# A change to a kernel

A Trainium2 kernel in raw Bass. Each change is traced through the code before it is run; then its result is given, and at the end why.

## The inputs

From the reference program:

~~~python
D_MODEL = 1024
BATCH = 1
SEQ = 512
DEPTH = 1
DEC_BATCH = 1
DEC_SEQ = 1024
PAST_LEN = 128
HEAD_DIM = 64
N_Q_A = 8
N_KV_A = 2
GROUP_A = N_Q_A // N_KV_A
N_HEADS_B = 8
WIDTH_A = N_Q_A * HEAD_DIM
WIDTH_B = N_HEADS_B * HEAD_DIM
MIX_WIDTH = WIDTH_A + WIDTH_B
KV_WIDTH_A = N_KV_A * HEAD_DIM
IN_PROJ_WIDTH = WIDTH_A + 2 * KV_WIDTH_A + 3 * WIDTH_B
Q_BLOCK = 128
GRID_W = 64
ROPE_AXIS_DIM = HEAD_DIM // 2
ROPE_THETA = 10000.0
NA_KH = 8
NA_KW = 16
D_FF = 2816
CONV_W = 3
PLE_DIM = 256
EPS = 1e-6
kernel_name = "hymba_gqa_natten_convffn_ple_encoder"
_drawn_inputs = setup_inputs
def setup_inputs(seed: int = 0) -> dict:
    key = jax.random.key(seed)
    ks = jax.random.split(key, 24)
    f32 = jnp.float32
    def nrm(k, shape, scale):
        return jax.random.normal(k, shape, f32) * scale
    def gain(k, shape):
        return 1.0 + 0.05 * jax.random.normal(k, shape, f32)
    return {
        "x_prompt": nrm(ks[0], (BATCH, SEQ, D_MODEL), 1.0),
        "x_sample": nrm(ks[1], (DEC_BATCH, DEC_SEQ, D_MODEL), 1.0),
        "p_prompt": nrm(ks[2], (DEPTH, BATCH, SEQ, PLE_DIM), 1.0),
        "p_sample": nrm(ks[3], (DEPTH, DEC_BATCH, DEC_SEQ, PLE_DIM), 1.0),
        "attn_norm": gain(ks[4], (DEPTH, D_MODEL)),
        "w_in": nrm(ks[5], (DEPTH, D_MODEL, IN_PROJ_WIDTH), D_MODEL ** -0.5),
        "q_norm_a": gain(ks[6], (DEPTH, HEAD_DIM)),
        "k_norm_a": gain(ks[7], (DEPTH, HEAD_DIM)),
        "rpb_b": nrm(ks[8], (DEPTH, N_HEADS_B, 2 * NA_KH - 1, 2 * NA_KW - 1), 0.1),
        "out_norm_a": gain(ks[9], (DEPTH, WIDTH_A)),
        "out_norm_b": gain(ks[10], (DEPTH, WIDTH_B)),
        "w_out": nrm(ks[11], (DEPTH, MIX_WIDTH, D_MODEL), MIX_WIDTH ** -0.5),
        "ffn_norm": gain(ks[12], (DEPTH, D_MODEL)),
        "w_up": nrm(ks[13], (DEPTH, D_MODEL, 2 * D_FF), D_MODEL ** -0.5),
        "conv_w": nrm(ks[14], (DEPTH, CONV_W, 2 * D_FF), CONV_W ** -0.5),
        "conv_b": nrm(ks[15], (DEPTH, 2 * D_FF), 0.02),
        "w_down": nrm(ks[16], (DEPTH, D_FF, D_MODEL), D_FF ** -0.5),
        "ple_norm": gain(ks[17], (DEPTH, D_MODEL)),
        "w_ple_gate": nrm(ks[18], (DEPTH, D_MODEL, D_MODEL), D_MODEL ** -0.5),
        "w_ple": nrm(ks[19], (DEPTH, PLE_DIM, D_MODEL), PLE_DIM ** -0.5),
        "final_norm": gain(ks[20], (D_MODEL,)),
    }
def setup_inputs(seed=0):
    import zlib
    import numpy as np
    out = dict(_drawn_inputs(seed))
    spreads = {}
    factors = {'conv_b': 4.965, 'ple_norm': 21.724}
    for name, (base, spread) in spreads.items():
        noise = np.random.default_rng([zlib.crc32(name.encode()), seed]).standard_normal(out[name].shape)
        drawn = base * np.exp(spread * noise) if base else spread * noise
        out[name] = __import__('jax').numpy.asarray(drawn.astype(out[name].dtype))
    for name, factor in factors.items():
        out[name] = (out[name] * factor).astype(out[name].dtype)
    return out
~~~

## The kernel

This version passes the check below. Parts that the changes do not touch are left out, as marked.

~~~python
from contextlib import ExitStack
import numpy as np
import concourse.bass as bass
from concourse import mybir
F32 = mybir.dt.float32
F32R = mybir.dt.float32r
ALU = mybir.AluOpType
ACT = mybir.ActivationFunctionType
AXX = mybir.AxisListType.X
P = 128
D = 1024
KT = D // P
TP, TS = 512, 1024
T = TP + TS
GT = 512
G = T // GT
DH = 64
NPAIR_A, NPAIR_B = 4, 4
# ... lines 19 to 23 left out
GRID = 64
NA_KH, NA_KW = 8, 16
RPB_R, RPB_C = 2 * NA_KH - 1, 2 * NA_KW - 1
NEG = 2.0 ** 100
QSCALE = 1.0 / np.sqrt(DH)
N_IN = 18
# ... lines 30 to 38 left out
NA_TILES = 5
ITEMS = 24
# ... lines 41 to 44 left out
NA_ROWS, NA_COLS, VROWS = 8, 16, 4
NA_WIDE = P // VROWS
NA_LEFT = [min(max(NA_COLS * t - NA_KW // 2, 0), GRID - NA_WIDE) for t in range(GRID // NA_COLS)]
BLOCK_KEYS = VROWS * GRID
VBLOCKS = T // BLOCK_KEYS
KEY_BLOCKS = [(0, 2), (2, 3), (3, 3)]
TAB_BLOCK0 = [1, 1, 0]
TAB_ROWS, TAB_COLS = 4 * VROWS, NA_WIDE + NA_COLS
RPB_PADDED = (NA_ROWS + TAB_ROWS - 1, NA_COLS + TAB_COLS - 1)
# ... lines 54 to 56 left out
    _, g, t, _ = item(m)
    if kind == "A":
        return (0, TP) if g == 0 else (TP, TS)
    block, n = KEY_BLOCKS[g]
# ... lines 61 to 63 left out
V_FIRST = ITEMS - 1
def build(nc, a):
    ctx = ExitStack()
    with ctx:
        def sem(name):
            return ctx.enter_context(nc.semaphore(name))
        base = ((nc.sbuf_base + 31) // 32) * 32
        KB = 1024
# ... lines 72 to 85 left out
        tok_std = c("tok_std", [24])
        tok_r = c("tok_r", [24])
# ... lines 88 to 91 left out
        ident = c("ident", [P])
# ... lines 93 to 100 left out
        NH = c("NH", [KT, T], F32R)
        NL = c("NL", [KT, T], F32R)
        WH = c("WH", [2, D], F32R)
        WL = c("WL", [2, D], F32R)
        raw = c("raw", [2, D])
# ... lines 106 to 108 left out
        H = c("H", [KT, T])
        X0 = c.at
        END = nc.sbuf_usable_end
        def over(name, t, shape, dt=F32R, plus=0):
            return nc.alloc_sbuf_tensor_at(name, [P] + list(shape), dt, offset=t + plus)
# ... lines 114 to 133 left out
        obh = c("obh", [T], F32R)
# ... lines 135 to 140 stand in the diff
        QA0, KHA0, KLA0 = (c(name, [T]) for name in ("QA0", "KHA0", "KLA0"))
# ... lines 142 to 145 left out
        VA = [nc.alloc_sbuf_tensor_at(f"VA{s}", [P, T // P, DH], F32, offset=value_home + 3 * KB * s) for s in range(2)]
        c = Region(value_home + 12 * KB)
        probs_home = c.at
# ... lines 149 to 155 stand in the diff
        PR = c("PR", [2, 3 * P])
# ... lines 157 to 160 left out
        vraw = c("vraw", [T])
# ... lines 162 to 172 left out
        to = c("to", [2, 2, GT])
# ... lines 174 to 181 left out
        AH = c("AH", [4, GT], F32R)
# ... lines 183 to 188 left out
        RING = [RB[:, 0], RB[:, 1], RB[:, 2], RB[:, 3], EX[:, 2], EX[:, 3]]
# ... lines 190 to 204 left out
        ps = ctx.enter_context(nc.psum_tensor("ps", [P, 8, GT], F32))
        def flat(t):
            return t.rearrange("p a b -> p (a b)")
        def at_least(eng, s, v):
            if not isinstance(v, int) or v > 0:
                eng.wait_ge(s, v)
        def cols(g, n=GT):
            return slice(g * n, (g + 1) * n)
        c_ld = sem("c_ld")
        w_ld = [sem("w_ld0"), sem("w_ld1")]
        w_sc = sem("w_sc")
        w_hi = sem("w_hi")
        w_lo = sem("w_lo")
        w_done = sem("w_done")
# ... lines 219 to 227 left out
        def load_weight(sp, n, slot, wait=True, row=None):
# ... lines 229 to 241 left out
        def split_hi(act, n, slot, scaled, more=0):
# ... lines 243 to 252 left out
        def three_pass(out, wh, wl, xh, xl, first, last, onto=False):
            nc.tensor.matmul(out, wh, xh, start=first, stop=False, skip_group_check=onto)
            nc.tensor.matmul(out, wh, xl, start=False, stop=False, skip_group_check=onto)
            return nc.tensor.matmul(out, wl, xh, start=False, stop=last, skip_group_check=onto)
        def project(out, slot, g, ks=range(KT), first=True, last=True):
# ... lines 258 to 261 left out
        st_mm, st_std, st_r, st_bc, st_ok = (sem(f"st_{x}") for x in ("mm", "std", "r", "bc", "ok"))
# ... lines 263 to 271 left out
            mm.then_inc(st_mm, 1)
# ... lines 273 to 281 stand in the diff
                pe.wait_ge(st_ok, free)
            for j in range(4):
                col = tok_r[:, 4 * b + j:4 * b + j + 1].to_broadcast([P, P])
                mm = nc.tensor.transpose(ps[:, bank, cols(j, P)], col, ident[:, :])
            mm.then_inc(st_bc, 1)
# ... lines 287 to 290 left out
        x_sq, x_acc, x_hi, x_lo = (sem(f"x_{x}") for x in ("sq", "acc", "hi", "lo"))
        p_rdy = sem("p_rdy")
        a_ev, b_ev = sem("a_ev"), sem("b_ev")
        q_sq, q_low, q_mean, q_std, q_rec, q_n, q_part, q_fin, blk_ok = (
            sem(f"q_{x}") for x in ("sq", "low", "mean", "std", "rec", "n", "part", "fin", "blk"))
        q_cos = sem("q_cos")
# ... lines 297 to 312 stand in the diff
                 ("ones_half", ones_half), ("final_g", final_g), ("convw", convw), ("convb", convb)]
        def group_ready(eng, n, g):
            if g == 2:
                eng.wait_ge(w_done, n + 1)
            elif isinstance(n, int) and n < 2:
                eng.wait_ge(p_rdy, 2 * g + n + 1)
# ... lines 319 to 325 left out
        def first_part_ready(eng, by_part, whole, n, k):
            if k == KT - 1:
                eng.wait_ge(whole, n + 1)
# ... lines 329 to 334 stand in the diff
                at_least(sp, x_sq, KT * (g - 1) + k + 1)
# ... lines 336 to 345 left out
            def store_plain(i, slot):
                row = ROW[i, slot]
                if PART[i, slot] == "v":
                    sp.wait_ge(HALF_EV[slot], 3 * (i + 1))
                    nc.sync.dma_start(a["qkv"][row], (ob if slot else oa)[:]).then_inc(HALF_ST[slot], 16)
                else:
# ... lines 352 to 358 stand in the diff
                    if is_key:
                        nc.sync.dma_start(a["qkl"][row], low[:].bitcast(F32)).then_inc(HALF_ST[slot], 16)
            def store_head(i):
# ... lines 362 to 372 stand in the diff
                    store_head(i - 1)
                store_plain(i, 1)
                if i == 2:
                    sp.wait_ge(x_sq, KT * G)
                    sp.wait_ge(x_acc, (POOLED - 1) * G)
                    nc.sync.dma_start(mask_in[:], a["in_na_mask"]).then_inc(mk_ld, 16)
# ... lines 379 to 381 left out
                if i == NA_TILES + 1:
                    sp.wait_ge(mk_st, 16)
                    sp.wait_ge(st_h, 32 * NA_TILES)
                    sp.wait_ge(q_mean, 3 * NA_TILES)
                    sp.wait_ge(q_fin, 3 * NA_TILES)
                    sp.wait_ge(x_lo, KT * G)
# ... lines 388 to 394 stand in the diff
            pool.sem_inc(w_sc, 2)
# ... lines 396 to 423 left out
        def s1_tensor(pe):
            SUMBANK, ROWBANK = 6, 7
            def sums(g):
                pe.wait_ge(x_acc, (POOLED - 1) * (g + 1))
                pe.wait_ge(x_sq, KT * (g + 1))
                for j in range(4):
                    out = ps[:, SUMBANK, j:j + 1]
                    nc.tensor.matmul(out, accx[:, g % 2, cols(j, P)], ones_d[:, 0:1], start=True, stop=False)
                    nc.tensor.matmul(out, sq_direct[g][:, 0, cols(j, P)], ones_d[:, 0:1], start=False, stop=False)
# ... lines 433 to 439 stand in the diff
            def main(i, g, second):
                n = i * 2 + second
                if g == 0:
                    pe.wait_ge(w_lo, n + 1)
                at_least(pe, b_ev if second else a_ev, (i - 1) * 3 + g + 1)
                signal_group(project(ps[:, 3 * second + g, :], second, g), g)
# ... lines 446 to 450 left out
            def first_body():
# ... lines 452 to 476 left out
                mm.then_inc(w_done, 1)
                sums(2)
# ... lines 479 to 484 stand in the diff
                main(i, 1, 0)
                mean(i - 1, 1)
                main(i, 2, 0)
# ... lines 488 to 490 left out
                main(i, 2, 1)
            first_body()
            body(1)
# ... lines 494 to 503 stand in the diff
                nc.scalar.dma_start(raw[:, n, :], a["w"][n]).then_inc(w_ld[n], 16)
            for name, t in SMALL:
                nc.scalar.dma_start(plain_view(t), a[name]).then_inc(c_ld, 16)
            act.wait_ge(begun, 1)
            nc.scalar.activation(warm[:], warm[:], ACT.Copy).then_inc(begun, 1)
# ... lines 509 to 541 left out
            def high_plain(i, slot):
# ... lines 543 to 545 left out
                for g in range(G):
                    act.wait_ge(HALF_EV[slot], 3 * i + g + 1)
                    nc.scalar.activation((obh if slot else oah)[:, cols(g)], (ob if slot else oa)[:, cols(g)], ACT.Copy,
                                         scale=-QSCALE if PART[i, slot] == "q" else 1.0).then_inc(HALF_HI[slot], 1)
            def high_head(i):
                at_least(act, st_h, 32 * i)
                for g in range(G):
# ... lines 553 to 558 stand in the diff
                    act.wait_ge(x_lo, KT * G)
                    act.wait_ge(x_acc, (POOLED - 1) * G)
                if i <= NA_TILES:
                    square(i - 1, 0)
                    square(i - 1, 1)
                    std(i - 1, 0)
# ... lines 565 to 576 stand in the diff
                    nc.scalar.activation(mask_r[:], mask_in[:], ACT.Copy).then_inc(mk_hi, 1)
            x_split(0)
            x_split(1)
            act.wait_ge(c_ld, 16 * len(SMALL))
# ... lines 581 to 587 left out
            row(1)
            rms_std(act, 3, 4, 6)
# ... lines 590 to 597 stand in the diff
            def x_low(g):
                for k in range(KT):
                    dve.wait_ge(x_hi, KT * g + k + 1)
                    nc.vector.tensor_tensor(NL[:, k, cols(g)], xst[:, k, :], NH[:, k, cols(g)].bitcast(F32),
                                            ALU.subtract).then_inc(x_lo, 1)
                    if g == 0:
                        for n in range(2):
                            first_part_ready(dve, k_hi, w_hi, n, k)
                            part = cols(k, P)
# ... lines 607 to 650 left out
            def out_plain(i, g, slot):
# ... lines 652 to 655 left out
                dst = (ob if slot else oa)[:, cols(g)]
                r = rstd[:, cols(g)]
                if PART[i, slot] == "q":
                    dst = dst.rearrange("p (t r c) -> p r t c", r=NA_ROWS, c=NA_COLS)
                    bank, r = (x.rearrange("p (r t c) -> p r t c", r=NA_ROWS, c=NA_COLS) for x in (bank, r))
                elif ROW[i, slot] > NA_TILES:
# ... lines 662 to 667 stand in the diff
                split_lo(dve, i * 2 + 1, 1)
# ... lines 669 to 677 left out
                if head:
# ... lines 679 to 685 stand in the diff
                        low_plain(i, 0, g)
                if head:
# ... lines 688 to 693 stand in the diff
# ... lines 694 to 699 left out
# ... lines 700 to 713 stand in the diff
            dve.wait_ge(st_ok, 3)
# ... lines 715 to 732 stand in the diff
        FIRST_BLOCK = [sum(UNIT_BLOCKS[:b]) for b in range(6)]
        POOL_ADDS = [n - 1 if n == TP // P else n - 3 for n in UNIT_BLOCKS]
        FIRST_SUM = [sum(POOL_ADDS[:b]) for b in range(6)]
# ... lines 736 to 745 left out
        def every_unit(eng, phase, squares):
# ... lines 747 to 756 left out
            p = NPAIR_A - 1
# ... lines 758 to 766 stand in the diff
            return flat(ps[:, 2 * (m % 2):2 * (m % 2) + 2, :])[:, 0:w]
# ... lines 768 to 773 left out
        def places(w):
            b0, b1 = split_blocks(w)
            return sorted((kb, kn, n) for n, (kb, kn) in enumerate(b0 + b1))
        def fills(kind, p, name):
# ... lines 778 to 785 stand in the diff
            return p * 96 + 96 if kind == "A" else (p - NPAIR_A) * 32 + 48
        def load_piece(kind, name, row, s, dst, done):
            if kind == "B":
                nc.sync.dma_start(dst, piece(name, row, s)).then_inc(done, 16)
                return
            for half in range(2):
                src = a[name][bass.ds(row, 1), cols(2 * half + s, DH // 2), :].rearrange("a p n -> p (a n)")
# ... lines 793 to 807 left out
        def load_keys(kind, i, s):
            row = QROW[kind](i)[1]
            if kind == "B":
                load_both(i, 1, s, KH["B"][s][:], k_ld["B"][s])
            else:
                for half in range(2):
                    load_piece(kind, "qkh", row, s, KH[kind][s][cols(half, DH), :], k_ld[kind][s])
            load_piece(kind, "qkl", row, s, KL[kind][s][0:DH, :], k_ld[kind][s])
# ... lines 816 to 824 stand in the diff
            return t[:, (m // 2) % 2, n0 * b:n0 * b + n, cols(m % 2, P)]
        def turned_src(b, n):
            return ps[:, TBANK + b, 0:n * P].rearrange("p (a c) -> p a c", c=P)
        def turned_dst_b(m, w):
# ... lines 829 to 836 stand in the diff
# ... lines 837 to 839 left out
# ... lines 840 to 852 stand in the diff
                    step(kind, p, i, m, before, after)
            steps("B", NPAIR_A, 0, range(LAP), "A", "B")
            with eng.Fori(0, NPAIR_B - 1) as i:
                steps("B", i + NPAIR_A, i, range(LAP, ITEMS), "B", "B")
                steps("B", i + (NPAIR_A + 1), i + 1, range(LAP), "B", "B")
            steps("B", NPAIR - 1, NPAIR_B - 1, range(LAP, ITEMS), "B", None)
# ... lines 859 to 861 left out
        def s2_sync(sp):
            def load_table(i, s):
# ... lines 864 to 866 left out
                row = RPB_PADDED[1]
                for r in range(NA_ROWS):
                    src = bass.AP(tensor=a["rpb_tensor"], offset=(i * 2 + s) * (RPB_PADDED[0] * row) + row * r,
                                  ap=[[1, NA_COLS], [row, TAB_ROWS], [1, TAB_COLS]])
                    nc.sync.dma_start(TR[cols(r, NA_COLS), :, :], src).then_inc(t_ld[s], 16)
            def scored(p, s):
# ... lines 873 to 890 stand in the diff
                for s in range(2):
                    scored_a(i - 1, s)
# ... lines 893 to 906 stand in the diff
                    load_queries("B", i, s)
# ... lines 908 to 915 stand in the diff
            pool.wait_ge(k_ld["A"][0], keys_landed("A", 0))
            nc.gpsimd.memset(KL["A"][0][DH:DH + 1, :], 1.0).then_inc(zeroed, 1)
        def s2_pool(pool):
# ... lines 919 to 924 stand in the diff
                pool.wait_ge(t_ld[s], (i + 1) * (16 * NA_ROWS))
                if not isinstance(i, int) or i:
                    pool.wait_ge(m_done, i * ITEMS + ((NPAIR_A - 1) * ITEMS + 12 * (s + 1)))
# ... lines 928 to 968 left out
        def s2_tensor(pe):
            def values(kind, p, s):
                pe.wait_ge(v_ld["A"], 16)
                for b in range(2):
                    pe.wait_ge(t_free[b], fills(kind, p, ("V", s)) - 1 + T_FREE)
                    pe.sem_inc(pe_passed, 1)
                    for j in range(6):
# ... lines 976 to 990 stand in the diff
# ... lines 991 to 994 left out
                left = NA_LEFT[t] * VROWS
# ... lines 996 to 998 left out
                nc.tensor.matmul(out, QS["B"][s][:, at:at + P].bitcast(F32R), keys(KH["B"][s]), start=True, stop=False)
                nc.tensor.matmul(out, Q2[s][:, at:at + P].bitcast(F32R), keys(KL["B"][s]), start=False, stop=True).then_inc(s_rdy, 1)
# ... lines 1001 to 1010 left out
                    mm = nc.tensor.matmul(ps[:, 2 * (t % 2) + c0 // GT, :], q, KH["A"][s][:, k0 + c0:k0 + c0 + GT].bitcast(F32R),
                                          start=True, stop=True)
# ... lines 1013 to 1022 left out
                nc.tensor.matmul(ps[:, 4 + kb % 2, :], KH["A"][s][:, k:k + P].bitcast(F32R), QS["A"][s][:, cols(g)].bitcast(F32R),
                                 start=True, stop=False)
# ... lines 1025 to 1029 left out
                nc.tensor.matmul(ps[:, 4 + kb % 2, :], KL["A"][s][0:DH + 1, k:k + P].bitcast(F32R), Q2A[s][0:DH + 1, cols(g)].bitcast(F32R),
                                 start=False, stop=True).then_inc(st_rdy, 1)
# ... lines 1032 to 1071 left out
                        nc.tensor.matmul(bank[cols(half, DH), 0:HALF_Q], VA[s][:, window("A", 4 * b)[0] // P + kb, :],
                                         PT[:, b % 2, kb, cols(half, HALF_Q)], start=kb == 0, stop=kb == n - 1)
# ... lines 1074 to 1082 left out
            def norm_row(kind, p, b):
# ... lines 1084 to 1088 left out
                mm.then_inc(r_rdy, 1)
            def weigh_both(p, b, m, before):
                s = b // 3
# ... lines 1092 to 1098 stand in the diff
                for kb, kn in key_blocks(w):
# ... lines 1100 to 1109 left out
            def step(kind, p, i, m, before, after):
# ... lines 1111 to 1124 left out
                if m % 4 == 0 and m:
# ... lines 1126 to 1137 stand in the diff
            values("A", 0, 1)
            max_rows(0, 0)
            pe.wait_ge(zeroed, 1)
# ... lines 1141 to 1156 stand in the diff
                nc.scalar.activation(probs(m, w), SC[:, m % 2, 0:w], ACT.Exp, bias=nmax[:, m:m + 1], scale=-1.0,
                                     accum_out=rsum[:, m:m + 1]).then_inc(e_done, 1)
            def turned(kind, p, m, b):
                _, w = window(kind, m)
                act.wait_ge(t_rdy[b], fills(kind, p, ("T", m)))
# ... lines 1162 to 1180 left out
            def step(kind, p, i, m, before, after):
# ... lines 1182 to 1193 left out
                if after is None and m in (6, 10):
                    n = OUT0 + m // 10
# ... lines 1196 to 1202 stand in the diff
                    spread_copy(p - 1, 5)
# ... lines 1204 to 1215 left out
            def square(p, g):
                act.wait_ge(o_done, p * 6 + (3 + g + 1 + O_FREE))
                act.wait_ge(o_acc, p * G + g + ACC_FREE_O)
                src = H[:, bass.ds(p, 1), cols(g)].rearrange("p a n -> p (a n)")
                nc.scalar.activation(sqo[:], src, ACT.Square).then_inc(o_sq, 1)
# ... lines 1221 to 1223 left out
            stage_left(act, 0)
# ... lines 1225 to 1239 stand in the diff
                if kind == "A":
# ... lines 1241 to 1305 left out
            def step(kind, p, i, m, before, after):
# ... lines 1307 to 1328 left out
                    out("A", p - 1, 5)
# ... lines 1330 to 1336 stand in the diff
            values(0, 0)
# ... lines 1338 to 1657 left out
        PRODUCTS = [("a", A11, "p_lo", 6, True, False), ("a", A21, "p_lo", 7, True, False), ("a", A22, "p_hi", 7, False, True),
# ... lines 1659 to 1734 left out
        def z_evicted(eng, idx, second=True):
# ... lines 1736 to 2659 left out
        block = ctx.enter_context(nc.Block())
# ... lines 2661 to 2728 left out
def layout(x):
# ... lines 2730 to 2738 left out
# ... lines 2739 to 2745 stand in the diff
    tiles += [tile(w_out[rows], P * m + k) for m in range(KT)]
# ... lines 2747 to 2769 left out
def program(nc, arrays):
# ... lines 2771 to 2776 left out
    a["qkv"] = nc.dram_tensor("qkv", (N_IN, P, T), F32, kind="Internal").ap()
# ... lines 2778 to 2783 stand in the diff
    a["in_na_mask"] = a["na_mask"]
    a["na_mask"] = nc.dram_tensor("na_mask_r", (P, T), F32, kind="Internal").ap()
# ... lines 2786 to 2796 left out
~~~

## The check

Each version is built for the chip and then run in the instruction-level simulator with its race detector on. The run must end, and the outputs must be finite and agree with the reference within bounds. A version can fail by a data race, a semaphore race, a deadlock, NaN or inf, wrong values, a read of memory that it has not written, or a refusal by the build. The simulator fills memory that was never written with NaN and refuses most reads of bytes that still belong to an earlier tile. The race detector takes semaphore waits and drains, with what follows from them, as order. Queue order serves between TensorE's matmuls and transposes, except in the row-tile case below; on another engine it does not order a compute instruction's write after an earlier compute instruction's read, whatever the distance. It also counts as data races, when nothing orders them, two engines on one PSUM bank and 32-partition quadrant, reads included; two matmuls from different row tiles of one tiling mode into one bank and quadrant; and two Pool instructions in which different Q7 cores both read or both write the same 16 partitions, the cores being counted from each operand's start partition. A wait on an engine's compute instruction covers its earlier compute instructions. Most reads of SBUF or PSUM bytes last written under another tensor's name are refused, padding included.

## Change 1, to the kernel above

~~~diff
--- before.py
+++ after.py
@@ -135,6 +135,8 @@
         sq_direct = [over("sqd0", X0, [2, GT], F32, 12 * KB), over("sqd1", X0, [2, GT], F32, 16 * KB), over("sqd2", X0, [2, GT], F32, 20 * KB)]
         qs = c("qs", [G, GT])
         qsh = nc.alloc_sbuf_tensor_at("qsh", [P, 2, GT], F32R, offset=c.at)
+        VWH, VWL = over("VWH", X0, [2, D], F32R, 6 * KB), over("VWL", X0, [2, D], F32R, 26 * KB)
+        value_out = over("value_out", X0, [6, 2 * P], F32, 14 * KB)
         accx = c("accx", [2, GT])
         assert c.at <= END
         c = Region(late)
@@ -149,7 +151,7 @@
         PT = nc.alloc_sbuf_tensor_at("PT", [P, 2, TS // P, GT], F32, offset=probs_home)
         c = Region(probs_home + 16 * KB)
         PF = nc.alloc_sbuf_tensor_at("PF", [P, 2, 3, 2 * P], F32, offset=probs_home)
-        VF = [nc.alloc_sbuf_tensor_at(f"VF{n}", [P, len(NA_LEFT), P], F32, offset=probs_home + (6 + 2 * n + 2 * (n > 2)) * KB) for n in range(VBLOCKS)]
+        VF = [nc.alloc_sbuf_tensor_at(f"VF{n}", [P, len(NA_LEFT), P], F32, offset=X0 + 2 * n * KB if n < 3 else probs_home + 2 * n * KB) for n in range(VBLOCKS)]
         lows_home = c.at
         c = Region(lows_home + 16 * KB)
         key_sum, key_part = c("key_sum", [2, GT]), c("key_part", [GT])
@@ -273,9 +275,9 @@
         def rms_std(act, call, n, bank):
             act.wait_ge(st_mm, call)
             nc.scalar.activation(tok_std[:, 0:n], ps[:, bank, 0:n], ACT.Sqrt, bias=eps[:, 0:1]).then_inc(st_std, 1)
-        def rms_recip(dve, call, n):
+        def rms_recip(dve, call, n, at=0):
             dve.wait_ge(st_std, call)
-            nc.vector.reciprocal(tok_r[:, 0:n], tok_std[:, 0:n]).then_inc(st_r, 1)
+            nc.vector.reciprocal(tok_r[:, at:at + n], tok_std[:, 0:n]).then_inc(st_r, 1)
         def rms_spread(pe, call, b, number, bank, free=None):
             pe.wait_ge(st_r, call)
             if free is not None:
@@ -297,16 +299,27 @@
         st_a, st_b, st_h = sem("st_a"), sem("st_b"), sem("st_h")
         a_hi, b_hi, h_hi, a_lo, b_lo, h_lo = (sem(x) for x in ("a_hi", "b_hi", "h_hi", "a_lo", "b_lo", "h_lo"))
         t_ldc = sem("t_ldc")
-        BODIES = N_IN // 2
-        PART = {(i, slot): "vqk"[(row - NA_TILES) % 3]
-                for i in range(BODIES) for slot, row in ((0, 2 * i), (1, NA_TILES + i if i < NA_TILES else 2 * i + 1))
+        BODIES, VALUE_BODY = N_IN // 2, N_IN // 2 - 2
+        PART = {(i, slot): "v" if row == NA_TILES else "kq"[(row - NA_TILES) % 2]
+                for i in range(VALUE_BODY) for slot, row in ((0, 2 * i), (1, NA_TILES + i if i < NA_TILES else 2 * i + 1))
                 if slot or i >= NA_TILES}
+        TOKEN_TILES, VALUE_BUFS = T // P, 6
+        VALUES = 2 * TOKEN_TILES
         ROW = {(i, slot): (2 * i + slot if i >= NA_TILES else NA_TILES + i) for i, slot in PART}
         HALF_EV, HALF_HI, HALF_LO, HALF_ST = (a_ev, b_ev), (a_hi, b_hi), (a_lo, b_lo), (st_a, st_b)
         def splits_before(i, slot):
             return sum(PART[x] != "v" for x in PART if x[1] == slot and x[0] < i)
         def stores_before(i, slot):
             return sum({"v": 16, "q": 64, "k": 80}[PART[x]] for x in PART if x[1] == slot and x[0] < i)
+        vt_rdy, vt_out = sem("vt_rdy"), sem("vt_out")
+        def value_done(eng, x):
+            i, t = divmod(x, TOKEN_TILES)
+            if t == TOKEN_TILES - 1:
+                eng.wait_ge(w_done, 2 * (VALUE_BODY + i) + 2)
+            else:
+                eng.wait_ge(vt_rdy, (TOKEN_TILES - 1) * i + t + 1)
+        def value_weights(i):
+            return (WH, WL) if i > VALUE_BODY else (VWH, VWL)
         g_ld, begun, k_hi, k_lo, mk_ld, mk_hi, mk_st = (sem(x) for x in ("g_ld", "begun", "k_hi", "k_lo", "mk_ld", "mk_hi", "mk_st"))
         SMALL = [("eps", eps), ("ones_d", ones_d), ("ident", ident)]
         LATER = [("blk", blk), ("qk_g", qk_g), ("rope_c", rope_c), ("rope_s", rope_s),
@@ -329,6 +342,10 @@
             else:
                 eng.wait_ge(by_part, 2 * k + n + 1)
         POOLED = KT - 2
+        vt_st, VT_BASE = [c_ld, mk_st], [16 * len(SMALL), 16]
+        HALF_BUFS = VALUE_BUFS // 2
+        def values_stored(eng, half, n):
+            eng.wait_ge(vt_st[half], VT_BASE[half] + n * (32 * HALF_BUFS))
         def s1_sync(sp):
             def load_x(g, k):
                 at_least(sp, x_lo, KT * (g - 1) + k + 1)
@@ -352,7 +369,7 @@
                     sp.wait_ge(HALF_LO[slot], 3 * splits_before(i + 1, slot))
                     high, low = (obh, obl) if slot else (oah, oal)
                     is_key = PART[i, slot] == "k"
-                    n = (row - NA_TILES - 1) // 3 * 2 + is_key
+                    n = row - NA_TILES - 1
                     for s in range(2):
                         for half, t in enumerate((high, high if is_key else low)):
                             nc.sync.dma_start(a["heads"][n, s, cols(half, DH)], t[cols(s, DH), :].bitcast(F32)).then_inc(HALF_ST[slot], 16)
@@ -362,11 +379,22 @@
                 sp.wait_ge(h_lo, 3 * (i + 1))
                 nc.sync.dma_start(a["qkh"][i], oqh[:].bitcast(F32)).then_inc(st_h, 16)
                 nc.sync.dma_start(a["qkl"][i], oql[:].bitcast(F32)).then_inc(st_h, 16)
+            def store_values(x):
+                i, t = divmod(x, TOKEN_TILES)
+                sp.wait_ge(vt_out, x + 1)
+                for r in range(P // GRID):
+                    row = t // 2 * BLOCK_KEYS + t % 2 * (P // GRID) + r
+                    dst = bass.AP(tensor=a["values_tensor"], offset=(2 * i * T + row) * P, ap=[[VROWS * P, GRID], [T * P, 2], [1, P]])
+                    nc.sync.dma_start(dst, value_out[cols(r, GRID), x % VALUE_BUFS, :].rearrange("p (a n) -> p a n", a=2)).then_inc(vt_st[x // HALF_BUFS % 2], 16)
             store_plain(0, 1)
             for i in range(1, BODIES):
                 if i < BODIES - 1:
                     load_weight(sp, i * 2 + 2, 0)
                     load_weight(sp, i * 2 + 3, 1)
+                if i >= VALUE_BODY:
+                    for x in range(TOKEN_TILES):
+                        store_values((i - VALUE_BODY) * TOKEN_TILES + x)
+                    continue
                 if i >= NA_TILES:
                     store_plain(i, 0)
                 if i <= NA_TILES:
@@ -388,7 +416,7 @@
                     sp.wait_ge(x_acc, (POOLED - 1) * G)
                     load_queries("A", 0, 0)
                     load_keys("A", 0, 0)
-                    load_values("A", 0)
+                    load_values()
             sp.wait_ge(t_ldc, 16 * len(LATER))
         def s1_pool(pool):
             nc.gpsimd.memset(warm[:], 0.0).then_inc(begun, 1)
@@ -433,7 +461,7 @@
                     mm = nc.tensor.matmul(out, sq_direct[g][:, 1, cols(j, P)], ones_d[:, 0:1], start=False, stop=True)
                 mm.then_inc(st_mm, 1)
             def spread(g):
-                rms_spread(pe, g + 1, 0, g + 1, ROWBANK, g if g else None)
+                rms_spread(pe, g + 1, g, g + 1, ROWBANK, g if g else None)
             def slice_of(n, g, k):
                 return three_pass(ps[:, 3 * n + g, :], WH[:, n, cols(k, P)], WL[:, n, cols(k, P)],
                                   NH[:, k, cols(g)], NL[:, k, cols(g)], k == 0, k == KT - 1)
@@ -479,6 +507,22 @@
                 spread(2)
                 pe.wait_ge(st_ok, G)
                 pe.wait_ge(blk_ok, 1)
+            def value_tile(x):
+                i, t = divmod(x, TOKEN_TILES)
+                if t == 0:
+                    pe.wait_ge(w_lo, 2 * (VALUE_BODY + i) + 2)
+                if x < VALUE_BUFS:
+                    pe.wait_ge(b_ev if x >= G else a_ev, 3 * (VALUE_BODY - 1) + x % G + 1)
+                else:
+                    pe.wait_ge(vt_out, x - VALUE_BUFS + 1)
+                wh, wl = value_weights(VALUE_BODY + i)
+                out = ps[:, x % VALUE_BUFS, 0:2 * P].rearrange("p (a n) -> p a n", a=2)
+                for k in range(KT):
+                    mm = three_pass(out, NH[:, k, cols(t, P)], NL[:, k, cols(t, P)], wh[:, :, cols(k, P)], wl[:, :, cols(k, P)], k == 0, k == KT - 1)
+                if t == TOKEN_TILES - 1:
+                    mm.then_inc(w_done, 2)
+                else:
+                    mm.then_inc(vt_rdy, 1)
             def body(i):
                 main(i, 0, 0)
                 mean(i - 1, 0)
@@ -494,10 +538,11 @@
             with pe.Fori(2, NA_TILES) as i:
                 body(i)
             body(NA_TILES)
-            with pe.Fori(NA_TILES + 1, BODIES) as i:
-                for second in range(2):
-                    for g in range(G):
-                        main(i, g, second)
+            for second in range(2):
+                for g in range(G):
+                    main(VALUE_BODY - 1, g, second)
+            for x in range(VALUES):
+                value_tile(x)
         def s1_scalar(act):
             nc.scalar.dma_start(flat(gains[:]), a["gains"]).then_inc(g_ld, 16)
             for n in range(2):
@@ -553,6 +598,22 @@
                     act.wait_ge(q_fin, 3 * i + g + 1)
                     nc.scalar.activation(oqh[:, cols(g)], oq[:, cols(g)], ACT.Copy,
                                          scale=-QSCALE if i < NA_TILES - 1 else 1.0).then_inc(h_hi, 1)
+            def value_hi(n):
+                act.wait_ge(w_sc, n + 1)
+                if n < 2 * VALUE_BODY + 2:
+                    act.wait_ge(q_fin, 3 * NA_TILES)
+                else:
+                    act.wait_ge(w_done, n - 3)
+                wh, _ = value_weights(n // 2)
+                nc.scalar.activation(wh[:, n % 2, :], raw[:, n % 2, :], ACT.Copy).then_inc(w_hi, 1)
+            def value_scaled(x):
+                if x == 0:
+                    act.wait_ge(st_r, G)
+                value_done(act, x)
+                if x >= VALUE_BUFS and x % HALF_BUFS == 0:
+                    values_stored(act, x // HALF_BUFS % 2, x // VALUE_BUFS)
+                t = x % TOKEN_TILES
+                nc.scalar.activation(value_out[:, x % VALUE_BUFS, :], ps[:, x % VALUE_BUFS, 0:2 * P], ACT.Copy, scale=tok_r[:, t:t + 1]).then_inc(vt_out, 1)
             def body(i):
                 split_hi(act, i * 2 + 1, 1, i * 2 + 2)
                 if i == 1:
@@ -565,12 +626,16 @@
                     square(i - 1, 2)
                     std(i - 1, 1)
                     std(i - 1, 2)
-                if i < BODIES - 1:
+                if i == VALUE_BODY - 1:
+                    value_hi(2 * VALUE_BODY)
+                else:
                     split_hi(act, i * 2 + 2, 0, i * 2 + 3)
                 if i >= NA_TILES:
                     high_plain(i, 0)
                 if i <= NA_TILES:
                     high_head(i - 1)
+                if i == VALUE_BODY - 1:
+                    value_hi(2 * VALUE_BODY + 1)
                 high_plain(i, 1)
                 if i == 3:
                     act.wait_ge(mk_ld, 16)
@@ -590,8 +655,12 @@
             row(2)
             act.wait_ge(t_ldc, 16 * len(LATER))
             nc.scalar.activation(blk_r[:], blk[:], ACT.Copy).then_inc(blk_ok, 1)
-            for i in range(1, BODIES):
+            for i in range(1, VALUE_BODY):
                 body(i)
+            for x in range(VALUES):
+                value_scaled(x)
+                if x in (1, 3):
+                    value_hi(2 * VALUE_BODY + 2 + x // 2)
             act.wait_ge(begun, 2)
             nc.scalar.activation(warm[:], warm[:], ACT.Exp).then_inc(begun, 1)
         def s1_vector(dve):
@@ -662,6 +731,10 @@
                     dst = dst.rearrange("p (b c r) -> p b r c", c=GRID, r=VROWS)
                     bank, r = (x.rearrange("p (b r c) -> p b r c", r=VROWS, c=GRID) for x in (bank, r))
                 nc.vector.tensor_tensor(dst, bank, r, ALU.mult).then_inc(HALF_EV[slot], 1)
+            def value_lo(n):
+                dve.wait_ge(w_hi, n + 1)
+                wh, wl = value_weights(n // 2)
+                nc.vector.tensor_tensor(wl[:, n % 2, :], raw[:, n % 2, :], wh[:, n % 2, :].bitcast(F32), ALU.subtract).then_inc(w_lo, 1)
             def body(i):
                 head = i <= NA_TILES
                 first = out_plain if i >= NA_TILES else (lambda i, g, _: out_a(i, g))
@@ -679,7 +752,9 @@
                     rotary(i - 1, 0)
                     head_norm(i - 1, 2)
                 first(i, 2, 0)
-                if i < BODIES - 1:
+                if i == VALUE_BODY - 1:
+                    value_lo(2 * VALUE_BODY)
+                else:
                     split_lo(dve, i * 2 + 2, 0)
                 if i >= NA_TILES:
                     for g in range(G):
@@ -688,6 +763,8 @@
                     rotary(i - 1, 1)
                     low_head(i - 1, 0)
                 out_plain(i, 0, 1)
+                if i == VALUE_BODY - 1:
+                    value_lo(2 * VALUE_BODY + 1)
                 if head:
                     rotary(i - 1, 2)
                     low_head(i - 1, 1)
@@ -700,14 +777,14 @@
                 low_plain(i, 1, 2)
             x_low(0)
             x_low(1)
-            rms_recip(dve, 1, 4)
+            rms_recip(dve, 1, 4, 0)
             x_low(2)
-            rms_recip(dve, 2, 4)
+            rms_recip(dve, 2, 4, 4)
             dve.wait_ge(st_ok, 1)
             out_a(0, 0)
             out_plain(0, 0, 1)
             split_lo(dve, 2, 0)
-            rms_recip(dve, 3, 4)
+            rms_recip(dve, 3, 4, 8)
             dve.wait_ge(st_ok, 2)
             out_a(0, 1)
             out_plain(0, 1, 1)
@@ -715,18 +792,21 @@
             dve.wait_ge(t_ldc, 16 * len(LATER))
             out_a(0, 2)
             out_plain(0, 2, 1)
-            for i in range(1, BODIES):
+            for i in range(1, VALUE_BODY):
                 body(i)
+            for slot in range(2):
+                value_lo(2 * VALUE_BODY + 2 + slot)
         t_ld, tab = ([sem(f"{x}{s}") for s in range(2)] for x in ("t_ld", "tab"))
         q_ld, k_ld = ({kind: [sem(f"{x}{kind}{s}") for s in range(2)] for kind in "AB"} for x in ("q_ld", "k_ld"))
-        v_ld = {kind: sem(f"v_ld{kind}") for kind in "AB"}
+        v_ld = {"A": sem("v_ldA")}
+        vf_ld, VF_BASE = [mk_ld, g_ld, t_ldc], [16, 16, 16 * len(LATER)]
         all_stored = sem("all_stored")
         zeroed, pe_passed, dve_passed, sp_passed = (sem(x) for x in ("zeroed", "pe_passed", "dve_passed", "sp_passed"))
         s_rdy, m_done, e_done = sem("s_rdy"), sem("m_done"), sem("e_done")
         t_rdy, t_free = ([sem(f"{x}{b}") for b in range(2)] for x in ("t_rdy", "t_free"))
-        ri_ok, r_rdy, pv_done, o_copy, o_sum, o_done, o_sq, o_acc, v_rdy, v_free = (
-            sem(x) for x in ("ri_ok", "r_rdy", "pv_done", "o_copy", "o_sum", "o_done", "o_sq", "o_acc", "v_rdy", "v_free"))
-        T_FREE = ACC_FREE_O = V_FREE = 1
+        ri_ok, r_rdy, pv_done, o_copy, o_sum, o_done, o_sq, o_acc = (
+            sem(x) for x in ("ri_ok", "r_rdy", "pv_done", "o_copy", "o_sum", "o_done", "o_sq", "o_acc"))
+        T_FREE = ACC_FREE_O = 1
         O_FREE = E_FREE = 2
         st_rdy, a_exp, row_t, row_ok, p_sum, d_sum = (sem(x) for x in ("st_rdy", "a_exp", "row_t", "row_ok", "p_sum", "d_sum"))
         UNIT_BLOCKS = [TP // P, TS // P, TS // P] * 2
@@ -758,9 +838,9 @@
             for b in range(2, 6):
                 phase(p, b, (p, b - 1), (p, b + 1) if b < 5 else None)
                 squares(p, b)
-        TBANK, PVBANK, RBANK, VBANK = 4, 6, 7, 3
+        TBANK, PVBANK, RBANK = 4, 6, 7
         PVBANK_B = (6, 2)
-        QROW = {"A": lambda i: (i, 4, 5), "B": lambda i: (i * 3 + 6, i * 3 + 7, i * 3 + 8)}
+        QROW = {"A": lambda i: (i, 4, 5), "B": lambda i: (i * 2 + 6, i * 2 + 7)}
         def probs(m, w):
             return PR[:, m % 2, 0:w]
         def score_bank(m, w):
@@ -778,8 +858,9 @@
             if kind == "A":
                 return name[1] + 1
             return (p - NPAIR_A) * (ITEMS // 2) + (2 + name[1] // 2 + 1)
-        def value_fills(p, block):
-            return (p - NPAIR_A) * VBLOCKS + block
+        VALUES_OF = [0, 0, 1, 1, 1, 2]
+        def values_landed(p, g):
+            return (p - NPAIR_A) * (32 * VALUES_OF.count(g)) + (32 * VALUES_OF.count(g) + VF_BASE[g])
         def keys_landed(kind, p):
             return 96 if kind == "A" else (p - NPAIR_A) * 32 + 48
         def queries_landed(kind, p):
@@ -816,9 +897,13 @@
         def load_masks(s):
             nc.sync.dma_start(Q2[s][DH:P, :], a["na_mask"][0:DH]).then_inc(q_ld["B"][s], 16)
             nc.sync.dma_start(KL["B"][s][DH:P, :], a["na_mask"][DH:P]).then_inc(k_ld["B"][s], 16)
-        def load_values(kind, i):
-            row = QROW[kind](i)[2]
-            nc.sync.dma_start(vraw[:], a["qkv"][bass.ds(row, 1)].rearrange("a p n -> p (a n)")).then_inc(v_ld[kind], 16)
+        def load_values():
+            nc.sync.dma_start(vraw[:], a["qkv"][NA_TILES]).then_inc(v_ld["A"], 16)
+        def load_block(i, n):
+            for half in range(2):
+                at = n * BLOCK_KEYS + NA_LEFT[2 * half] * VROWS
+                src = bass.AP(tensor=a["values_tensor"], offset=i * (T * P) + at * P, ap=[[P, P], [NA_LEFT[1] * VROWS * P, 2], [1, P]])
+                nc.sync.dma_start(VF[n][:, 2 * half:2 * half + 2, :], src).then_inc(vf_ld[VALUES_OF[n]], 16)
         def turned_dst(t, m, w, b):
             n0 = len(split_blocks(w)[0])
             n = len(split_blocks(w)[b])
@@ -829,8 +914,6 @@
             return PF[:, (m // 2) % 2, 0:len(key_blocks(w)), cols(m % 2, P)]
         def value_src(b):
             return ps[:, TBANK + b, 0:6 * DH].rearrange("p (a c) -> p a c", c=DH)
-        def value_part(block):
-            return flat(VF[block][:]), ps[:, VBANK, :]
         def read_out(kind, p, m, before, middle):
             if m == 2 and before == "B" and not middle:
                 return p - 1, 5
@@ -840,13 +923,6 @@
         FIRST_ORDER = [2, 0, 1, 3, 4, 5, 6, 7]
         oh_hi, oh_lo = sem("oh_hi"), sem("oh_lo")
         LAP = 4
-        VALUE_BLOCK = {0: 1, 2: 2, 3: 3, 5: 4, 8: 5}
-        def new_values(kind, p, m, after, values_b, mine=range(VBLOCKS)):
-            block = VALUE_BLOCK.get(m)
-            if kind == "B" and block in mine:
-                values_b(p, block)
-            if m == V_FIRST and after == "B" and 0 in mine:
-                values_b(p + 1, 0)
         def every_pair(eng, step):
             def steps(kind, p, i, ms, before, after):
                 for m in ms:
@@ -873,18 +949,24 @@
                 sp.wait_ge(s_rdy, p * ITEMS + 12 * (s + 1))
             def scored_a(p, s):
                 sp.wait_ge(st_rdy, p * sum(UNIT_BLOCKS) + sum(UNIT_BLOCKS[:3]) * (s + 1))
+            def weighed(i, b):
+                sp.wait_ge(pv_done, i * 6 + ((NPAIR_A - 1) * 6 + b))
+                sp.sem_inc(sp_passed, 1)
             load_keys("A", 0, 1)
             load_queries("A", 0, 1)
             load_weight(sp, OUT0, 0)
             load_weight(sp, OUT0 + 1, 1)
-            sp.wait_ge(st_a, stores_before(BODIES, 0))
-            sp.wait_ge(st_b, stores_before(BODIES, 1))
+            sp.wait_ge(st_a, stores_before(VALUE_BODY, 0))
+            sp.wait_ge(st_b, stores_before(VALUE_BODY, 1))
+            for half in range(2):
+                values_stored(sp, half, VALUES // VALUE_BUFS)
             sp.sem_inc(all_stored, 1)
-            sp.wait_ge(t_rdy[1], fills("A", 0, ("V", 1)))
-            load_values("B", 0)
+            for half in range(2):
+                sp.wait_ge(t_rdy[half], fills("A", 0, ("V", 1)))
+            for n in range(3):
+                load_block(0, n)
             load_queries("B", 0, 0)
             load_keys("B", 0, 0)
-            sp.wait_ge(mk_st, 16)
             load_masks(0)
             load_table(0, 0)
             with sp.Fori(1, NPAIR_A) as i:
@@ -893,14 +975,14 @@
                     load_queries("A", i, s)
             load_table(0, 1)
             scored_a(NPAIR_A - 1, 1)
+            sp.wait_ge(pv_done, NPAIR_A * 6 - 1)
+            for n in range(3, VBLOCKS):
+                load_block(0, n)
             load_queries("B", 0, 1)
             load_keys("B", 0, 1)
             load_masks(1)
             with sp.Fori(1, NPAIR_B) as i:
                 load_table(i, 0)
-                sp.wait_ge(v_rdy, value_fills(i + (NPAIR_A - 1), VBLOCKS))
-                sp.sem_inc(sp_passed, 1)
-                load_values("B", i)
                 for s in range(2):
                     scored(i + (NPAIR_A - 1), s)
                     sp.sem_inc(sp_passed, 1)
@@ -908,8 +990,16 @@
                     load_keys("B", i, s)
                     if s == 0:
                         load_table(i, 1)
+                        weighed(i, 4)
+                        load_block(i, 0)
+                        load_block(i, 1)
+                weighed(i, 5)
+                load_block(i, 2)
+                weighed(i, 6)
+                for n in range(3, VBLOCKS):
+                    load_block(i, n)
         def s2_presets(pool):
-            for s, count in ((o_done, O_FREE), (o_acc, ACC_FREE_O), (t_free[0], T_FREE), (t_free[1], T_FREE), (v_free, V_FREE),
+            for s, count in ((o_done, O_FREE), (o_acc, ACC_FREE_O), (t_free[0], T_FREE), (t_free[1], T_FREE),
                              (a_exp, E_FREE), (e_done, NPAIR_A * ITEMS), (r_rdy, NPAIR_A * 6), (o_copy, NPAIR_A * 6)):
                 pool.sem_inc(s, count)
             pool.wait_ge(w_sc, OUT0)
@@ -919,6 +1009,9 @@
             for n, (v, value) in enumerate(((blk[:], 1.0), (KL["A"][1][DH:DH + 1, :], 1.0), (neg1[:], -1.0),
                                             (acc_o[0][:], 0.0), (acc_o[1][:], 0.0)), 1):
                 pool.wait_ge(zeroed, n)
+                if n == 5:
+                    for half in range(2):
+                        values_stored(pool, half, VALUES // VALUE_BUFS)
                 nc.gpsimd.memset(v, value).then_inc(zeroed, 1)
             pool.wait_ge(zeroed, 6)
             def table(i, s):
@@ -976,15 +1069,6 @@
                         mm = nc.tensor.transpose(ps[:, TBANK + b, cols(j, DH)], vraw[cols(s, DH), cols(6 * b + j, P)],
                                                  ident[cols(s, DH), cols(s, DH)])
                     mm.then_inc(t_rdy[b], 1)
-            def values_b(p, block):
-                if block == 0:
-                    pe.wait_ge(v_ld["B"], (p - NPAIR_A) * 16 + 16)
-                pe.wait_ge(v_free, value_fills(p, block) + V_FREE)
-                pe.sem_inc(pe_passed, 1)
-                for j, left in enumerate(NA_LEFT):
-                    at = block * BLOCK_KEYS + left * VROWS
-                    mm = nc.tensor.transpose(ps[:, VBANK, cols(j, P)], vraw[:, at:at + P], ident[:, :])
-                mm.then_inc(v_rdy, 1)
             def scores_b(p, m):
                 s, g, t, _ = item(m)
                 block, w = window("B", m)
@@ -1092,7 +1176,7 @@
                 for half in range(2):
                     pe.wait_ge(t_free[half], fills("B", p, ("T", m + half)) + T_FREE)
                 if m < 12 and m % 4 == 0:
-                    pe.wait_ge(v_free, value_fills(p, sum(KEY_BLOCKS[m // 4])) + V_FREE)
+                    pe.wait_ge(vf_ld[m // 4], values_landed(p, m // 4))
                 if m % 4 == 0:
                     pe.wait_ge(o_done, p * 6 + b - 1 + O_FREE)
                 first, w = window("B", m)
@@ -1126,12 +1210,10 @@
                     norm_row(kind, p, m // 4 - 1)
                 if m == 0 and before == "B":
                     norm_row(before, p - 1, 5)
-                if i is not None:
-                    new_values(kind, p, m, after, values_b)
-            pe.wait_ge(a_ev, 3 * BODIES)
+            pe.wait_ge(vt_out, VALUES - 3)
             max_pass(0, 0, 0)
             max_pass(0, 0, 1)
-            pe.wait_ge(b_ev, 3 * BODIES)
+            pe.wait_ge(vt_out, VALUES)
             values("A", 0, 0)
             max_pass(0, 0, 2)
             max_pass(0, 0, 3)
@@ -1141,16 +1223,11 @@
             for b in range(2):
                 pe.wait_ge(t_free[b], 2 + T_FREE)
             every_unit(pe, phase, lambda p, b: None)
-            values_b(NPAIR_A, 0)
             every_pair(pe, step)
         def s2_scalar(act):
             def values(p, s):
                 act.wait_ge(t_rdy[0], fills("A", p, ("V", s)))
                 nc.scalar.activation(VA[s][:, 0:6, :], value_src(0), ACT.Copy).then_inc(t_free[0], 1)
-            def values_b(p, block):
-                act.wait_ge(v_rdy, value_fills(p, block) + 1)
-                dst, src = value_part(block)
-                nc.scalar.activation(dst, src, ACT.Copy).then_inc(v_free, 1)
             def exps(kind, p, m):
                 _, w = window(kind, m)
                 act.wait_ge(m_done, p * ITEMS + m + 1)
@@ -1196,7 +1273,6 @@
                     split_hi(act, n, n % 2, n + 1)
                 if after is None and m in (15, 17):
                     ahead_hi(m == 17)
-                new_values(kind, p, m, after, values_b, (0, 2, 4))
                 if m % 4 == 0 and m:
                     spread_copy(p, m // 4 - 1)
                 if m == 0 and before == "B":
@@ -1225,15 +1301,11 @@
             every_unit(act, phase, squares)
             for m in range(2):
                 exps("B", NPAIR_A, m)
-            values_b(NPAIR_A, 0)
             every_pair(act, step)
         def s2_vector(dve):
             def values(p, s):
                 dve.wait_ge(t_rdy[1], fills("A", p, ("V", s)))
                 nc.vector.tensor_copy(VA[s][:, 6:12, :], value_src(1)).then_inc(t_free[1], 1)
-            def values_b(p, block):
-                dve.wait_ge(v_rdy, value_fills(p, block) + 1)
-                nc.vector.tensor_copy(*value_part(block)).then_inc(v_free, 1)
             def row_max(kind, p, m):
                 s, g, t, _ = item(m)
                 _, w = window(kind, m)
@@ -1330,7 +1402,6 @@
                 if i is not None:
                     if m % 4 == 2:
                         inverse(p, m // 4)
-                    new_values(kind, p, m, after, values_b, (1, 3, 5))
             row_max("A", 0, 0)
             row_max("A", 0, 1)
             row_max("A", 0, 2)
@@ -2739,7 +2810,7 @@
     k = np.arange(P)
     head = [pair[:P], pair[P:2 * P], pair[2 * P:3 * P], pair[3 * P:], 512 + k]
     head = [q[ROTARY] for q in head]
-    plain = [640 + k] + [768 + 512 * part + P * i + k for i in range(4) for part in range(3)]
+    plain = [640 + k] + [768 + 512 * part + P * i + k for i in range(4) for part in range(2)] + [1792 + P * i + k for i in range(4)]
     order = [y for two in zip(head, plain[:NA_TILES]) for y in two] + plain[NA_TILES:]
     rows = np.concatenate([pair, 512 + np.arange(512)])
     tiles = [tile(w_in, q) for q in order]
@@ -2778,6 +2849,7 @@
     for name in ("qkh", "qkl"):
         a[name] = nc.dram_tensor(name, (N_IN, P, T), F32, kind="Internal").ap()
     a["heads"] = nc.dram_tensor("heads", ((N_IN - NA_TILES - 1) // 3 * 2, 2, P, T), F32, kind="Internal").ap()
+    a["values_tensor"] = nc.dram_tensor("values", (NPAIR_B, T, P), F32, kind="Internal")
     a["hT"] = nc.dram_tensor("hT", (KT, P, T), F32, kind="Internal").ap()
     a["act"] = nc.dram_tensor("act", (NJ, P, T), F32, kind="Internal").ap()
     a["act_t"] = nc.dram_tensor("act_t", (4, NJ // 2, P, GT), F32, kind="Internal").ap()
~~~

### Trace

1. The hunks in order.
 - New stage-1 tensors VWH, VWL (8 KB each, X0+6 and X0+26 KB) and value_out (6 KB, X0+14 KB).
 - VF blocks 0-2 move to X0+0..6 KB; blocks 3-5 sit at probs_home+6..12 KB.
 - `rms_recip` gains `at`, and `spread` reads tok_r column group g.
 - PART, `heads` and QROW are renumbered for q,k pairs. VALUE_BODY = 7, with 24 value tiles.
 - vt_rdy and vt_out are new. c_ld and mk_st are reused for value stores; mk_ld, g_ld and t_ldc for VF loads.
 - SP gets `store_values`, PE `value_tile`, Act `value_hi`/`value_scaled`, Vector `value_lo`.
 - Stage 2 drops `values_b`, v_rdy, v_free and VBANK; SP gets `load_block` and `weighed`.
 - The layout reorders weights; DRAM gets `values`.

2. Weight order. `plain` has 1+8+4 = 13 entries, and with 5 heads that is 18. Tiles 10 to 13 are plain[5..8] = q2,k2,q3,k3. ROW for i=5,6 gives 10..13, and `"kq"[(row-5)%2]` gives row 6 'q', row 7 'k', row 13 'k'. Tiles 14..17 are values of pairs 0..3. `heads` index row-6 runs 0..7 against a size of 12//3*2 = 8. QROW B (2i+6, 2i+7) names the stored rows. The numbering agrees.

3. Value product. lhsT is NH over 128 tokens and rhs is `wh[:, :, cols(k, P)]`, 256 columns, so the output is [tokens, 2 pairs x 128] in one bank. The three passes are NH·wh, NH·wl, NL·wh. The per-token factor is a [P,1] scale, `tok_r[:, t:t+1]`. `rms_recip(..., 0/4/8)` fills columns 0..11, Act waits st_r 3, and `rms_spread` uses `4*b+j` with b=g. ScalarE takes a pointer scale. Are the columns right at the group edge? t=4 is column 4, group 1, token 512: yes.

4. PSUM banks. x=0..2 wait a_ev 19..21 (banks 0-2) and x=3..5 wait b_ev 19..21 (banks 3-5), matching `3 * second + g` of body 6. x=6 waits vt_out 1 for bank 0; x=23 waits 18 for bank 5. In stage 2, `vt_out, VALUES - 3` = 21 leaves x=21..23 in banks 3,4,5. The first two max passes have 512 keys and use `2*(t%2)`, banks 0 and 2. Later passes and the transposes in 4,5 follow vt_out 24. No shared bank.

5. Completion counts. w_done is 14 after body 6, then 16 and 18. `value_done` asks vt_rdy 11i+t+1 for t<11 and w_done 16 or 18 at t=11. PE asks w_lo 16 and 18. value_hi(16) waits w_done 13 and value_hi(17) waits 14, the last uses of WH slots 0 and 1. value_lo follows w_hi, so WL is covered too.

6. Can the weight chain lock? SP issues the load of 15 after w_lo 14, which Vector makes at the start of body 6. Act then needs w_sc 16 for value_hi(15), and Vector reaches value_lo(15) after out_plain(6,0,1). Act's high_plain(6,0) needs slot-0 output. SP loads 16 and 17 ahead of its value stores, and Act asks for them after x=1 and x=3, by which time value_lo(15) has run. The order has no cycle.

7. value_out reuse. Each tile makes two 16-count DMAs, three tiles per half, so 96 a round. x=6 waits c_ld 48+96, and the next half-0 store needs vt_out 7. x=9 does the same on mk_st with 16+96. The final count is 4*96 on each. No in-flight store of a later round can fill an earlier wait.

8. DRAM layout. Tile t holds two grid rows; row = t//2*256 + t%2*2 + r with a step of 4 keys per column, which is the (c r) order of the old key layout. `load_block` reads at + p with NA_LEFT = [0,8,24,32]; the pair stride is 32 keys. The top is 1376+32+127 = 1535 < 1536. SP waits for both halves before loading. The removed mk_st 16 wait is implied by the mk_st total.

9. VF landing. Groups hold 2, 3 and 1 blocks, so pair 4 waits 64+16, 96+16 and 32+16*len(LATER). KEY_BLOCKS uses blocks 0-1, 2-4, 3-5, and PE has waited group 1 before group 2 reads 3,4. For the next pair, `weighed` 4, 5, 6 releases blocks 0-1 after unit 3, block 2 after unit 4, and 3-5 after unit 5. Units are s*3+g, so these are the last readers. No wait on SP needs a load that SP issues later.

10. First load of blocks 3-5. Their bytes lie in the first half of PT (two halves of 8*512*4 = 16 KB). pv_done 23 means A unit 22 is weighed. It is b=4, slot 0, and unit 23 is in slot 1. TensorE's reads are therefore over. Is another engine, summing denominators, still reading slot 0? The Pool add and PE phase lines are left out, so whether a wait places those reads ahead of that pv_done is not visible. This stays open, without evidence of failure.

11. X0 overlays. VWH covers part of sqd0, and value_out covers sqd0 and sqd1. Their sums precede st_mm 3 and st_r 3, which the later chain includes. value_hi(14) waits `q_fin` 15 for head scratch. Where the mask tensors and acc_o lie is left out. The free gaps 0..6 and 20..26 KB fit one 6 KB row each, and Pool waits on both store halves before memset of acc_o[1]. VF0-2 load after both t_rdy, which PE makes after vt_out 24, when the stage-1 PE and Act work is over.

12. Names and types. VWH, VWL, value_out and VF are each written under their own names before any read. value_out and VF are F32, VWH and VWL F32R as WH and WL are. `then_inc(w_done, 2)` is the one compute increment above 1 that the change adds on an instruction. The Trainium skill's kernel overview says compute semaphores increment by 1, and nothing visible shows the builder refusing 2.

13. Weighing. Counts, banks, layouts and buffer reuse close. The open places are the denominators' reads of PT slot 0 against the early VF load, and the hidden X0 map. The riskiest new access is the load of VF blocks 3-5; `sp.wait_ge(pv_done, NPAIR_A * 6 - 1)` closes it for TensorE. The forecast is a pass, with a data race as the main alternative.

Verdict before the run: it passes the check (chance of passing: 68 in 100).

### Result

The version passed the check. It also gave the right result on a Trainium2 chip.

## Why change 1 passed

A near version failed with a semaphore race:

~~~text
SemaphoreRace: Activation (I-9407) waits for semaphore $151 vt_st >= 32, which can be met by SP (I-357) (incremented it to 16), SP (I-358) (incremented it to 32) and also by SP (I-363) (incremented it to 80), SP (I-364) (incremented it to 96): on hardware the wait may pass after either.
~~~

From that version to this one (the hunks that bear on the fault; one other is left out):

~~~diff
--- before.py
+++ after.py
@@ -312,5 +312,5 @@
         def stores_before(i, slot):
             return sum({"v": 16, "q": 64, "k": 80}[PART[x]] for x in PART if x[1] == slot and x[0] < i)
-        vt_rdy, vt_out, vt_st = sem("vt_rdy"), sem("vt_out"), sem("vt_st")
+        vt_rdy, vt_out = sem("vt_rdy"), sem("vt_out")
         def value_done(eng, x):
             i, t = divmod(x, TOKEN_TILES)
@@ -343,4 +343,8 @@
                 eng.wait_ge(by_part, 2 * k + n + 1)
         POOLED = KT - 2
+        vt_st, VT_BASE = [c_ld, mk_st], [16 * len(SMALL), 16]
+        HALF_BUFS = VALUE_BUFS // 2
+        def values_stored(eng, half, n):
+            eng.wait_ge(vt_st[half], VT_BASE[half] + n * (32 * HALF_BUFS))
         def s1_sync(sp):
             def load_x(g, k):
@@ -382,5 +386,5 @@
                     row = t // 2 * BLOCK_KEYS + t % 2 * (P // GRID) + r
                     dst = bass.AP(tensor=a["values_tensor"], offset=(2 * i * T + row) * P, ap=[[VROWS * P, GRID], [T * P, 2], [1, P]])
-                    nc.sync.dma_start(dst, value_out[cols(r, GRID), x % VALUE_BUFS, :].rearrange("p (a n) -> p a n", a=2)).then_inc(vt_st, 16)
+                    nc.sync.dma_start(dst, value_out[cols(r, GRID), x % VALUE_BUFS, :].rearrange("p (a n) -> p a n", a=2)).then_inc(vt_st[x // HALF_BUFS % 2], 16)
             store_plain(0, 1)
             for i in range(1, BODIES):
@@ -607,5 +611,6 @@
                     act.wait_ge(st_r, G)
                 value_done(act, x)
-                at_least(act, vt_st, 32 * (x - VALUE_BUFS + 1))
+                if x >= VALUE_BUFS and x % HALF_BUFS == 0:
+                    values_stored(act, x // HALF_BUFS % 2, x // VALUE_BUFS)
                 t = x % TOKEN_TILES
                 nc.scalar.activation(value_out[:, x % VALUE_BUFS, :], ps[:, x % VALUE_BUFS, 0:2 * P], ACT.Copy, scale=tok_r[:, t:t + 1]).then_inc(vt_out, 1)
@@ -954,5 +959,6 @@
             sp.wait_ge(st_a, stores_before(VALUE_BODY, 0))
             sp.wait_ge(st_b, stores_before(VALUE_BODY, 1))
-            sp.wait_ge(vt_st, 32 * VALUES)
+            for half in range(2):
+                values_stored(sp, half, VALUES // VALUE_BUFS)
             sp.sem_inc(all_stored, 1)
             for half in range(2):
@@ -1006,5 +1011,6 @@
                 pool.wait_ge(zeroed, n)
                 if n == 5:
-                    pool.wait_ge(vt_st, 32 * VALUES)
+                    for half in range(2):
+                        values_stored(pool, half, VALUES // VALUE_BUFS)
                 nc.gpsimd.memset(v, value).then_inc(zeroed, 1)
             pool.wait_ge(zeroed, 6)
~~~

The easiest place to break is the reuse of `value_out`. Tile 6 overwrites buffer 0 while SP may still be storing tiles 1 to 5. In the near version all stores increment one `vt_st`, and Activation waits `32 * (x - VALUE_BUFS + 1)`, which is 32 for x = 6. Tile 0's two stores reach 32, but later stores of other buffers were already in flight. The message names SP I-363 and I-364, which bring the count to 80 and 96 and are likely tile 2's.

The rule comes from the message, and the Trainium skill's DMA page states the same: increments of two DMAs in flight on one semaphore can fill each other's counts.

Here `vt_st[x // HALF_BUFS % 2]` alternates two semaphores every three tiles. `if x >= VALUE_BUFS and x % HALF_BUFS == 0` waits for everything issued on that half: x = 6 waits `c_ld` for 48 + 96, six stores after the base. The next store on it, tile 6's, waits `vt_out` 7, which only the guarded instruction gives. x = 9 does the same on `mk_st` with 16 + 96. The final wait asks a base plus 384 on each.

The trace in hindsight. The forecast was right. Step 7 decided it: 2 stores x 3 tiles x 16 = 96 a round, 4 rounds for 24 tiles, and the next store is held behind `vt_out`. Step 13 ranked the load of VF blocks 3 to 5 as the riskiest access, yet the near version failed at the place that step 7 closed.

Step 10 rested on left-out reads of PT, step 11 on the hidden map above `X0`, and step 6 on the unprinted body of `load_weight`. The pass settles these for the simulator, as well as the build's acceptance of `then_inc(w_done, 2)` in step 12. The separate chip run gave the right result.

To carry over. When a change adds a ring of buffers stored by DMA, check that each increment on a semaphore that a wait does not count is ordered after that wait or after the increments that the wait counts.
